# A change to a kernel

A Trainium2 kernel in raw Bass. Each change is traced through the code before it is run; then its result is given, and at the end why.

## The inputs

From the reference program:

~~~python
D_MODEL = 1024
BATCH = 1
SEQ = 512
DEPTH = 2
HEAD_DIM = 128
RET_HEADS = D_MODEL // (2 * HEAD_DIM)
RET_DK = HEAD_DIM
RET_DV = HEAD_DIM
HGRN_HEADS = D_MODEL // (2 * HEAD_DIM)
HGRN_DK = HEAD_DIM
HGRN_DV = HEAD_DIM
RET_WIDTH = RET_HEADS * RET_DV
HGRN_WIDTH = HGRN_HEADS * HGRN_DV
MIX_WIDTH = RET_WIDTH + HGRN_WIDTH
RET_QK_W = RET_HEADS * RET_DK
HGRN_QK_W = HGRN_HEADS * HGRN_DK
SPLIT_SIZES = (RET_QK_W, RET_QK_W, RET_WIDTH, RET_WIDTH,
               HGRN_QK_W, HGRN_QK_W, HGRN_WIDTH, HGRN_WIDTH)
IN_COLS = sum(SPLIT_SIZES)
D_FF = 2816
CONV_WIDTH = 3
CHUNK = 64
ROPE_BASE = 10000.0
EPS = 1e-6
N_MOD = 6
PLE_DIM = 256
HEAD_DIM_2 = 64
N_Q_HEADS = 16
N_KV_HEADS = 4
Q_PER_KV = N_Q_HEADS // N_KV_HEADS
WINDOW = 128
BLOCK = 128
ROPE_THETA = 10000.0
ATT_Q = N_Q_HEADS * HEAD_DIM_2
ATT_KV = N_KV_HEADS * HEAD_DIM_2
RW_HEADS = 16
RW_HEAD = 64
RW_DIM = RW_HEADS * RW_HEAD
DECAY_RANK = 64
ICLR_RANK = 64
GATE_RANK = 160
FFN_DIM = 2816
CONV_W = 3
def setup_inputs(seed=0):
    out = dict(first_inputs(seed))
    for name, value in second_inputs(seed + 1).items():
        if name != "x":
            out[name + "_2"] = value
    return out
def setup_inputs(seed=0):
    import zlib
    import numpy as np
    out = dict(_drawn_inputs(seed))
    spreads = {}
    factors = {'ret_norm_w': 6.259,
     'hgrn_norm_w': 5.295,
     'hgrn_lb_logits': 8.0,
     'norm2_w': 2.92,
     'conv_b': 8.0,
     'att_sinks_2': 4.739,
     'rw_gn_b_2': 4.947,
     'conv_b_2': 4.929}
    for name, (base, spread) in spreads.items():
        noise = np.random.default_rng([zlib.crc32(name.encode()), seed]).standard_normal(out[name].shape)
        drawn = base * np.exp(spread * noise) if base else spread * noise
        out[name] = __import__('jax').numpy.asarray(drawn.astype(out[name].dtype))
    for name, factor in factors.items():
        out[name] = (out[name] * factor).astype(out[name].dtype)
    return out
~~~

## The kernel

This version passes the check below. Parts that the changes do not touch are left out, as marked.

~~~python
from contextlib import ExitStack
import numpy as np
import concourse.bass as bass
from concourse import mybir
F32 = mybir.dt.float32
F32R = mybir.dt.float32r
I32 = mybir.dt.int32
ALU = mybir.AluOpType
ACT = mybir.ActivationFunctionType
AX = mybir.AxisListType
P = 128
D = 1024
S = 512
KD = D // P
# ... lines 15 to 21 left out
        self.eng, self.own, self.count, self.last = eng, own, 0, None
    def do(self, ins, signal=None):
        if signal is None:
            self.count += 1
            signal = (self.own, self.count)
        ins.then_inc(signal[0], 1)
        self.last = signal
        return signal
    def settle(self):
        if self.last is not None:
            self.eng.wait_ge(*self.last)
class Stage:
    def __init__(self, run, ctx, tag):
        self.run, self.nc, self.ctx, self.tag, self.sems = run, run.nc, ctx, tag, []
# ... lines 36 to 42 left out
    def sem(self, name):
        s = self.nc.alloc_semaphore(name=f"{self.tag}_{name}")
        self.sems.append(s)
        return s
# ... lines 47 to 74 left out
        before = sum(p[2] < end for p in self.pieces)
# ... lines 76 to 83 left out
        src, _, _, before, _ = self.pieces[n]
# ... lines 85 to 120 left out
class Weights:
# ... lines 122 to 165 left out
    def project_tokens(self, pe, outs, hh, hl, u, cols, hi_ready=None, lo_ready=None, after=None):
        s = self.take(pe)
        nk = D // cols
        for j in range(nk):
            k, b = u * nk + j, slice(s + j * cols, s + (j + 1) * cols)
# ... lines 171 to 180 left out
                mm = pe.matmul(out, hl[:, k, a], self.hi[:, b], start=False, stop=k == KD - 1)
            if j == nk - 1:
                mm.then_inc(self.ring.used, 1)
            if after is not None:
                after(k)
    def project_group(self, pe, outs, hh, hl, edge):
        for h in range(2):
            at = [self.take(pe) for _ in outs]
            for j in range(4):
                k = 4 * h + j
                edge.wait(pe, "hi", k + 1)
                for s, out in zip(at, outs):
                    a = slice(s + j * P, s + (j + 1) * P)
                    pe.matmul(out, self.hi[:, a], hh[:, k, :], start=k == 0, stop=False)
                    pe.matmul(out, self.lo[:, a], hh[:, k, :], start=False, stop=False)
                edge.wait(pe, "lo", k + 1)
                for s, out in zip(at, outs):
                    a = slice(s + j * P, s + (j + 1) * P)
                    mm = pe.matmul(out, self.hi[:, a], hl[:, k, :], start=False, stop=k == KD - 1)
                    if j == 3:
                        mm.then_inc(self.ring.used, 1)
class Edge:
    SUMS = {"sq": 8, "acc": 7, "sum": 1, "r": 1}
    TWICE = {"sq": 16, "acc": 14, "sum": 2, "r": 2}
    KINDS = {"first": {**SUMS, "xn": 8, "hi": 8, "h": 8, "lo": 8},
             "plain": {**SUMS, "x": 8, "xn": 8, "hi": 8, "h": 8, "lo": 8},
             "final": {**TWICE, "x": 16, "hi": 8, "lo": 8},
             "post": {**TWICE, "x": 8, "hi": 8, "lo": 8},
             "bare": {**SUMS, "x": 8, "hi": 8, "lo": 8},
             "last": {**SUMS, "x": 8},
             "again": {"xn": 8, "hi": 8, "lo": 8}}
    def __init__(self, run, kind):
        self.run, self.sems, self.base = run, run.edge_sems, dict(run.edge_base)
        for name, n in self.KINDS[kind].items():
            run.edge_base[name] += n
    def wait(self, eng, name, n):
        eng.wait_ge(self.sems[name], self.base[name] + n)
    def sig(self, name, n):
        return self.sems[name], self.base[name] + n
    def hi_ready(self, pe):
        return lambda k: self.wait(pe, "hi", k + 1)
    def lo_ready(self, pe):
        return lambda k: self.wait(pe, "lo", k + 1)
    def act_square(self, st, k, src, part=0):
        if k >= 2:
            self.wait(st.eng, "acc", 7 * part + k - 1)
        st.settle()
        st.do(st.eng.activation(self.run.w[:, k % 2, :], src, ACT.Square), self.sig("sq", 8 * part + k + 1))
    def dve_acc(self, st, k, part=0):
        acc, w = self.run.acc, self.run.w[:, k % 2, :]
        self.wait(st.eng, "sq", 8 * part + k + 1)
        st.settle()
        if k == 0:
            ins = st.eng.tensor_copy(acc[:, :], w)
        else:
            ins = st.eng.tensor_tensor(acc[:, :], acc[:, :], w, ALU.add)
        st.do(ins, self.sig("acc", 7 * part + k + 1))
    def pe_sum(self, pe, part=0):
        bank, ones = self.run.banks[6], self.run.ones
        self.wait(pe, "acc", 7 * part + 7)
        pe.matmul(bank[:, :], ones[:, :], self.run.acc[:, :], start=True, stop=False)
        self.wait(pe, "sq", 8 * part + 8)
        pe.matmul(bank[:, :], ones[:, :], self.run.w[:, 1, :], start=False, stop=True)\
            .then_inc(self.sems["sum"], 1)
    def act_ready(self, st):
        st.settle()
        st.do(st.eng.activation(self.run.spare[:, 0:1], self.run.eps[:, 0:1], ACT.Ln))
    def act_rstd(self, st, part=0):
        run = self.run
        self.wait(st.eng, "sum", part + 1)
        st.settle()
# ... lines 252 to 265 stand in the diff
                                           run.hh[:, k - 1, :].bitcast(F32), ALU.subtract), self.sig("lo", k))
    def act_affine(self, st, k, scale, shift):
        run = self.run
        w = run.w[:, k % 3, :]
        self.wait(st.eng, "xn", k + 1)
        st.do(st.eng.activation(run.hh[:, k, :], w, ACT.Identity, scale=scale[:, k:k + 1], bias=shift[:, k:k + 1]),
              self.sig("hi", k + 1))
        st.settle()
        st.do(st.eng.activation(w, w, ACT.Identity, scale=scale[:, k:k + 1], bias=shift[:, k:k + 1]),
              self.sig("h", k + 1))
    def dve_add(self, st, k, y, gain):
        run = self.run
        if k == 0:
            self.wait(st.eng, "r", 1)
        st.settle()
        st.do(st.eng.tensor_tensor(y, y, run.rstd[:, :], ALU.mult))
        st.settle()
        st.do(st.eng.scalar_tensor_tensor(out=run.x[:, k, :], in0=y, scalar=gain[:, k:k + 1], in1=run.x[:, k, :],
                                          op0=ALU.mult, op1=ALU.add), self.sig("x", k + 1))
    def dve_final(self, st, k, gain):
        run = self.run
        if k == 0:
            self.wait(st.eng, "r", 1)
        st.settle()
        st.do(st.eng.scalar_tensor_tensor(out=run.x[:, k, :], in0=run.x[:, k, :], scalar=gain[:, k:k + 1],
                                          in1=run.rstd[:, :], op0=ALU.mult, op1=ALU.mult), self.sig("x", 8 + k + 1))
    def act_high(self, st, k, scale, after=0):
        run = self.run
        self.wait(st.eng, "x", after + k + 1)
        st.settle()
        st.do(st.eng.activation(run.hh[:, k, :], run.x[:, k, :], ACT.Identity,
                                scale=1.0 if scale is None else scale[:, k:k + 1]), self.sig("hi", k + 1))
    def dve_low(self, st, k, scale):
        run = self.run
        self.wait(st.eng, "hi", k + 1)
        st.settle()
        hh, x = run.hh[:, k, :].bitcast(F32), run.x[:, k, :]
        if scale is None:
            ins = st.eng.tensor_tensor(run.hl[:, k, :], x, hh, ALU.subtract)
        else:
            ins = st.eng.scalar_tensor_tensor(out=run.hl[:, k, :], in0=x, scalar=scale[:, k:k + 1], in1=hh,
                                              op0=ALU.mult, op1=ALU.subtract)
        st.do(ins, self.sig("lo", k + 1))
    def dve_again(self, st, scale):
        run = self.run
        for k in range(KD + 1):
            if k < KD:
                st.settle()
                st.do(st.eng.tensor_tensor(run.w[:, k % 3, :], run.x[:, k, :], run.rstd[:, :], ALU.mult),
                      self.sig("xn", k + 1))
            if k:
                self.wait(st.eng, "hi", k)
                st.settle()
                st.do(st.eng.scalar_tensor_tensor(out=run.hl[:, k - 1, :], in0=run.w[:, (k - 1) % 3, :],
                                                  scalar=scale[:, k - 1:k], in1=run.hh[:, k - 1, :].bitcast(F32),
                                                  op0=ALU.mult, op1=ALU.subtract), self.sig("lo", k))
    def act_again_one(self, st, k, scale):
        run = self.run
        self.wait(st.eng, "xn", k + 1)
        st.settle()
        st.do(st.eng.activation(run.hh[:, k, :], run.w[:, k % 3, :], ACT.Identity, scale=scale[:, k:k + 1]),
              self.sig("hi", k + 1))
class Ada:
    def __init__(self, sc, run, sources, slots=2, raw=None, rows=2):
        self.run, self.src, self.SLOTS = run, sources, slots
        self.raw = sc.sb("ada_raw", [P, slots, 2, S]) if raw is None else raw
        self.ROWS, self.rows = rows, sc.sb("ada_rows", [P, rows, S])
        self.loaded = [sc.sem(f"ada_loaded{i}") for i in range(slots)]
        self.added, self.used = sc.sem("ada_added"), sc.sem("ada_used")
        self.steps, self.groups = len(sources), len(sources) // 4
    def load(self, sp, d):
# ... lines 337 to 361 left out
A_COLS = {"norm1": 8, "norm2": 8, "ret_w": 4, "hgrn_w": 4, "lb0": 4, "lb1": 4, "lsel": 1, "ada_b": 48,
# ... lines 363 to 367 left out
def offsets(cols):
    at, out = 0, {}
    for name, n in cols.items():
# ... lines 371 to 379 left out
        self.run = run
# ... lines 381 to 386 left out
    def op(self, st, ins, signal=None):
# ... lines 388 to 427 left out
def prologue(run, io, edge, nxt):
    with ExitStack() as ctx:
        sc = Stage(run, ctx, "pro")
# ... lines 431 to 439 left out
        banks = run.banks
        @block.sync
        def _(sp):
            def load(g, d):
                sp.dma_start(raw[:, 4 * g + d, :, :], io["ada"][0, g, d]).then_inc(ada_in[4 * g + d], 16)
            sp.dma_start(c_raw[:, :], io["c"]).then_inc(c_in, 16)
            for d in range(2):
                load(2, d)
                load(0, d)
            sp.dma_start(run.x[:, :, :], io["x"]).then_inc(x_in, 16)
            sp.dma_start(run.ones[:, :], io["ones"]).then_inc(first_in, 16)
            sp.dma_start(run.par_a[:, 0, :], io["a_par"][0]).then_inc(first_in, 16)
            for d in range(2, 4):
                load(2, d)
                load(0, d)
            for d in range(4):
                load(3, d)
                load(1, d)
            sp.dma_start(run.eye[:, :], io["eye"]).then_inc(run.const_in, 16)
            sp.dma_start(run.par_b[:, 0, :], io["b_par"][0]).then_inc(run.const_in, 16)
            for l in range(1, DEPTH):
                sp.dma_start(run.par_a[:, l, :], io["a_par"][l]).then_inc(run.const_in, 16)
                sp.dma_start(run.par_b[:, l, :], io["b_par"][l]).then_inc(run.const_in, 16)
            sp.dma_start(run.final_w[:, :], io["final_w"]).then_inc(run.const_in, 16)
            sp.wait_ge(run.const_in, run.CONSTS)
            sc.leave(sp)
        @block.gpsimd
        def _(pool):
            pool.wait_ge(ada_in[5], 16)
        @block.scalar
        def _(act):
            st = Steps(act, own_a)
            act.wait_ge(c_in, 16)
            st.do(act.activation(e[:, :], c_raw[:, :], ACT.Exp, scale=-1.0), (c_exp, 1))
            act.wait_ge(x_in, 16)
            for k in range(KD):
                edge.act_square(st, k, run.x[:, k, :])
            edge.act_ready(st)
            edge.act_rstd(st)
            for i in range(2):
                act.wait_ge(lines_made, i + 1)
                st.settle()
                st.do(act.activation(lines[0:1, i, :], banks[4 + i][0:1, :], ACT.Copy), (lines_kept, i + 1))
                nxt.first_pieces(st, i + 1)
            st.settle()
            sc.leave(act)
        @block.vector
        def _(dve):
            st = Steps(dve, own_v)
            for i, value in enumerate((EPS, 10.0 * float(np.log(2.0)), GN_EPS, 0.5)):
                st.do(dve.memset(run.eps[:, i:i + 1], value))
            dve.wait_ge(c_in, 16)
            dve.wait_ge(c_exp, 1)
            st.do(dve.tensor_scalar(e[:, :], e[:, :], 1.0, None, ALU.add))
            st.settle()
            st.do(dve.reciprocal(e[:, :], e[:, :]))
            st.settle()
            st.do(dve.tensor_tensor(run.c_act[:, :], c_raw[:, :], e[:, :], ALU.mult), (c_made, 1))
            for g in range(2):
                for d in range(4):
                    if g == 0 and d == 2:
                        for k in range(KD - 1):
                            edge.dve_acc(st, k)
                    dve.wait_ge(ada_in[4 * g + d], 16)
                    for j in range(2):
                        k, w = 2 * d + j, raw[:, 4 * g + d, j, :]
                        st.settle()
                        if k == 0:
                            ins = dve.tensor_scalar(rows[:, g, :], w, run.c_act[:, 0:1], None, ALU.mult)
                        else:
# ... lines 510 to 515 stand in the diff
            st.do(dve.tensor_tensor(run.mods[:, 0, 0:16], banks[7][:, 0:16],
                                    run.par_a[:, 0, A_AT["ada_b"][0]:A_AT["ada_b"][0] + 16], ALU.add))
            st.settle()
            sc.leave(dve)
        @block.tensor
        def _(pe):
            def line(i):
                for k in range(KD):
                    d = 4 * (2 + i) + k // 2
                    pe.wait_ge(ada_in[d], 16)
                    mm = pe.matmul(banks[4 + i][0:1, :], run.c_act[:, k:k + 1], raw[:, d, k % 2, :], start=k == 0,
                                   stop=k == KD - 1)
                mm.then_inc(lines_made, 1)
            def columns(g, row, one):
                for j in range(4):
                    mm = pe.matmul(banks[7][:, 4 * g + j:4 * g + j + 1], row[:, j * P:(j + 1) * P], one, start=True, stop=True)
                return mm
            pe.wait_ge(c_made, 1)
            line(0)
            pe.wait_ge(first_in, 32)
            edge.pe_sum(pe)
            line(1)
            for g in range(2):
                pe.wait_ge(lines_kept, g + 1)
                columns(2 + g, lines[0:1, g, :], run.ones[0:1, 0:1])
                pe.wait_ge(rows_made, g + 1)
                mm = columns(g, rows[:, g, :], run.ones[:, 0:1])
            mm.then_inc(cols_made, 1)
            sc.leave(pe)
def units_ma(io, l):
    units = [(io["a_wv"][l, g, u], D) for g in range(2) for u in range(4)]
    units += [(io["a_wh"][l, g, n], D) for g in range(2) for n in range(12)]
    return whole_units(units + [(io["a_wo"][l, n], D) for n in range(KD)])
def mixer_a(run, io, l, ws, edge, after, nxt):
    with ExitStack() as ctx:
        sc = Stage(run, ctx, f"ma{l}")
        x, banks, mods, par = run.x, run.banks, run.mods, run.par_a[:, l, :]
        hh, hl = run.hh, run.hl
        mh, ml = sc.sb("m_hi", [P, KD, S], F32R), sc.sb("m_lo", [P, KD, S], F32R)
        first_out = 8 + 24
        ada = Ada(sc, run, [io["ada"][0, g, d] for g in range(4, 12) for d in range(4)]) if l == 0 else None
        cos, sin = sc.sb("cos", [P, S]), sc.sb("sin", [P, S])
        decay = sc.sb("decay", [P, HEADS, S])
        masks = sc.sb("masks", [P, LEVELS, P], I32)
        reset = sc.sb("reset", [P, S])
        raw, sw = sc.sb("raw", [P, 2, S]), sc.sb("sw", [P, 2, S])
        rot = sc.sb("rot", [P, 2, 2, S])
        gate = sc.sb("gate", [P, 2, S])
        v_tok = sc.sb("v_tok", [P, 2, 4, S])
        kept = sc.sb("kept", [P, 1280])
        osq, orstd, merged = run.w[:, 0, :], run.w[:, 1, :], run.w[:, 2, :]
        sg, rs = run.rstd, run.acc
        hset = sc.sb("hset", [P, 3, S])
        omlb = sc.sb("omlb", [P, HEADS])
        lbt = sc.sb("lbt", [P, HEADS])
        lbw = sc.sb("lbw", [P, 2, HEADS])
        eb = run.spare[:, 2:4]
        cum = [hset[:, 0, :], rot[:, 0, 1, :]]
        kin = [hset[:, 1, :], rot[:, 1, 0, :]]
        qin = [hset[:, 2, :], rot[:, 1, 1, :]]
        ez, ln_a, ln_b = rot[:, 0, 0, :], cos, sin
        diff, qk = raw, sw
        kx, qx = decay[:, 0, :], decay[:, 1, :]
        ek, eq = decay[:, 2, 0:384], decay[:, 3, 0:384]
        near, far = kept[:, 0:512], kept[:, 512:1280]
        const_in = sc.sem("const_in")
        par_made = sc.sem("par_made")
        v_used = sc.sem("v_used")
        p_free = sc.sem("p_free")
        sw_in = [sc.sem("sw_in0"), sc.sem("sw_in1")]
        rot_made, sg_made, sg_used = sc.sem("rot_made"), sc.sem("sg_made"), sc.sem("sg_used")
        lbd_made, lbe_made, merged_made = sc.sem("lbd_made"), sc.sem("lbe_made"), sc.sem("merged_made")
        s_made, m_made = sc.sem("s_made"), sc.sem("m_made")
        o_made, o_free = sc.sem("o_made"), sc.sem("o_free")
        sq_made, sum_made, six_free, r_made = sc.sem("sq_made"), sc.sem("sum_made"), sc.sem("six_free"), sc.sem("r_made")
        mm_made = sc.sem("mm_made")
        ez_made, ezc_made, z_made = sc.sem("ez_made"), sc.sem("ezc_made"), sc.sem("z_made")
        b_made, kin_made = sc.sem("b_made"), sc.sem("kin_made")
        d_made, e_made, qk_made = sc.sem("d_made"), sc.sem("e_made"), sc.sem("qk_made")
        l_made, l_free = sc.sem("l_made"), sc.sem("l_free")
        ex_made, fx_made, far4_made, far6_made, far_kept = (sc.sem("ex_made"), sc.sem("fx_made"), sc.sem("far4_made"),
                                                            sc.sem("far6_made"), sc.sem("far_kept"))
        own_a, own_v = sc.sem("act_own"), sc.sem("dve_own")
        block = run.block
        EARLY = 8
        def ada_at(d):
            return (d - EARLY) // 2
        def cols(name):
            return par[:, A_AT[name][0]:A_AT[name][1]]
        def col(name, i):
            return par[:, A_AT[name][0] + i:A_AT[name][0] + i + 1]
        @block.sync
        def _(sp):
            sc.enter_and_clear(sp)
            sp.dma_start(cos[:, :], io["a_cos"]).then_inc(const_in, 16)
            sp.dma_start(sin[:, :], io["a_sin"]).then_inc(const_in, 16)
            sp.dma_start(decay[:, :, :], io["a_decay"]).then_inc(const_in, 16)
            sp.dma_start(masks[:, :, :], io["a_masks"]).then_inc(const_in, 16)
            sp.dma_start(reset[:, :], io["a_reset"]).then_inc(const_in, 16)
            for d in range(ada.steps if ada else 0):
                ada.load(sp, d)
            sc.leave(sp)
        @block.scalar
        def _(act):
            st = Steps(act, own_a)
            def silu_parts(i, dst):
                st.settle()
                st.do(act.activation(dst, banks[i % 2][:, :], ACT.Copy))
                if sg_count[0]:
                    act.wait_ge(sg_used, sg_count[0])
                st.settle()
                st.do(act.activation(sg[:, :], banks[i % 2][:, :], ACT.Tanh, scale=0.5), (p_free, i + 1))
                st.settle()
                st.do(act.activation(sg[:, :], sg[:, :], ACT.Identity, scale=0.5, bias=run.eps[:, 3:4]),
                      (sg_made, sg_count[0] + 1))
                sg_count[0] += 1
            sg_count = [0]
            def exps(h, levels):
                for li in levels:
                    g = 7 * h + li - 1
                    act.wait_ge(d_made, g + 1)
                    st.do(act.activation(diff[:, g % 2, :], diff[:, g % 2, :], ACT.Exp), (e_made, g + 1))
            def far_exps(h):
                b = cum[h % 2]
                act.wait_ge(b_made, h + 1)
                if h:
                    act.wait_ge(fx_made, h)
                for c in range(3):
                    st.settle()
                    st.do(act.activation(ek[:, c * P:(c + 1) * P], b[:, c * P:(c + 1) * P], ACT.Exp, scale=-1.0,
                                         bias=b[:, c * P + P - 1:c * P + P]))
                st.settle()
                st.do(act.activation(eq[:, :], b[:, P:S], ACT.Exp))
                st.settle()
                st.do(act.activation(eb[:, :], b[:, 2 * P - 1:3 * P:P], ACT.Exp), (ex_made, h + 1))
            def far_keep(h):
                act.wait_ge(far4_made, h + 1)
                act.wait_ge(o_made, HEADS + h)
                st.settle()
                st.do(act.activation(far[:, 0:512], banks[4][:, :], ACT.Copy))
                act.wait_ge(far6_made, h + 1)
                st.settle()
                st.do(act.activation(far[:, 512:768], banks[6][:, 0:256], ACT.Copy), (six_free, 5 + 2 * h))
            def forget_rates(h):
                if h == 0:
                    act.wait_ge(par_made, 1)
                act.wait_ge(ezc_made, h + 1)
                st.settle()
                st.do(act.activation(ln_a[:, :], ez, ACT.Ln, scale=lbt[:, h:h + 1], bias=1.0))
                st.settle()
                st.do(act.activation(ln_b[:, :], ez, ACT.Ln, bias=1.0))
                st.settle()
                st.do(act.activation(rs[:, :], ln_b[:, :], ACT.Exp, scale=-1.0), (z_made, h + 1))
            def squares(H):
                act.wait_ge(o_made, H + 1)
                st.settle()
                st.do(act.activation(osq[:, :], banks[5][:, :], ACT.Square), (sq_made, H + 1))
            def head_rstd(H):
                act.wait_ge(sum_made, H + 1)
                if H:
                    act.wait_ge(o_free, H)
                st.settle()
                st.do(act.activation(orstd[:, :], banks[6][:, :], ACT.Ln, scale=1.0 / P, bias=run.eps[:, 0:1]),
                      (six_free, H + 1 if H < HEADS else 2 * H - 2))
                st.settle()
                st.do(act.activation(orstd[:, :], orstd[:, :], ACT.Exp, scale=-0.5), (r_made, H + 1))
            if l:
                edge.act_rstd(st)
            for k in range(KD):
                edge.act_affine(st, k, run.scale, mods[:, l, 0:8])
                if k == 1:
                    ws.first_pieces(st, ws.head)
            sc.enter(act)
            act.wait_ge(lbd_made, 1)
            st.do(act.activation(lbw[:, :, :], lbw[:, :, :], ACT.Exp), (lbe_made, 1))
            for n in range(8):
                ws.high(st, n + 1)
                if n % 4 == 3:
                    act.wait_ge(*ws.done(n + 1))
                    for t in range(4):
                        st.settle()
                        st.do(act.activation(v_tok[:, n // 4, t, :], banks[2 + t][:, :], ACT.Copy),
                              (v_used, 4 * (n // 4) + t + 1))
            for G in range(9):
                J = G - 1
                for u in range(3):
                    i = 3 * G + u
                    if G < 8 or u == 0:
                        ws.high(st, 8 + i + 1)
                    if 0 <= J < 4:
                        if u == 1:
                            squares(J)
                        if u == 2:
                            head_rstd(J)
                    if J >= 4:
                        h = J - 4
                        if u == 0:
                            exps(h, [3, 4])
                            far_exps(h)
                            exps(h, [5])
                        if u == 1:
                            exps(h, [6, 7])
                        if u == 2:
                            far_keep(h)
                            squares(J)
                            if G < 8:
                                exps(G - 4, [1, 2])
                            head_rstd(J)
                    if u == 1 and 4 <= G < 8:
                        forget_rates(G - 4)
                    if G == 8:
                        continue
                    act.wait_ge(*ws.done(8 + i + 1))
                    if u == 2:
                        if G >= 2:
                            act.wait_ge(mm_made, G - 1)
                        silu_parts(i, gate[:, G % 2, :])
                    elif G < 4:
                        j = 2 * G + u
                        if j >= 2:
                            act.wait_ge(rot_made, j - 1)
                        st.do(act.activation(raw[:, u, :], banks[i % 2][:, :], ACT.Copy), (p_free, i + 1))
                        st.settle()
                        act.dma_start(sw[0:64, u, :], raw[64:128, u, :]).then_inc(sw_in[u], 16)
                        act.dma_start(sw[64:128, u, :], raw[0:64, u, :]).then_inc(sw_in[u], 16)
                    elif u == 0:
                        h = G - 4
                        if h:
                            act.wait_ge(kin_made, h)
                        st.settle()
                        st.do(act.activation(ez, banks[i % 2][:, :], ACT.Exp, scale=-1.0), (p_free, i + 1))
                    else:
                        silu_parts(i, qin[(G - 4) % 2])
                        if G == 4:
                            exps(0, [1, 2])
            for n in range(KD):
                ws.high(st, first_out + n + 1)
                if n == KD - 1:
                    after.act_ready(st)
                after.wait(act, "x", n + 1)
                after.act_square(st, n, x[:, n, :])
                if 0 < n < KD - 1:
# ... lines 758 to 762 left out
        def _(pe):
# ... lines 764 to 880 left out
            for n in range(2, KD):
                after.wait(pe, "x", n - 1)
# ... lines 883 to 886 left out
        def lower_bounds(st):
            dve = st.eng
            for i in range(2):
                st.settle()
                st.do(dve.tensor_copy(lbw[:, i, :], cols(f"lb{i}")))
# ... lines 892 to 948 left out
            st.do(dve.tensor_tensor(sw[:, u, :], sw[:, u, :], sin[:, :], ALU.mult))
            st.settle()
            st.do(dve.tensor_tensor(r, r, sw[:, u, :], ALU.add), (rot_made, 2 * h + u + 1))
        def forget(st, h, i):
            dve = st.eng
            dve.wait_ge(p_free, i + 1)
            st.settle()
            st.do(dve.tensor_scalar(ez, ez, float(np.exp(np.float32(43.0))), None, ALU.min), (ezc_made, h + 1))
        def forget_sums(st, h):
            dve = st.eng
            dve.wait_ge(z_made, h + 1)
            st.settle()
            st.do(dve.tensor_tensor(ln_a[:, :], ln_a[:, :], ln_b[:, :], ALU.subtract))
            st.settle()
            st.do(dve.tensor_tensor_scan(cum[h % 2], reset[:, :], ln_a[:, :], 0.0, ALU.mult, ALU.add),
                  (b_made, h + 1))
            st.settle()
            st.do(dve.scalar_tensor_tensor(out=kin[h % 2], in0=ez, scalar=omlb[:, h:h + 1], in1=rs[:, :],
                                           op0=ALU.mult, op1=ALU.mult), (kin_made, h + 1))
        def halves(ap, s):
            v = ap.rearrange("p (n two s) -> p n two s", two=2, s=s)
            return v[:, :, 0, :], v[:, :, 1, :]
        def sub(st, h, li):
            dve, s, g = st.eng, 1 << (li - 1), 7 * h + li - 1
            left, right = halves(cum[h % 2], s)
            dl, dr = halves(diff[:, g % 2, :], s)
            end = left[:, :, s - 1:s].broadcast_to(list(left.shape))
            st.settle()
            st.do(dve.tensor_tensor(dl, end, left, ALU.subtract))
            st.settle()
            st.do(dve.tensor_tensor(dr, right, end, ALU.subtract), (d_made, g + 1))
        def mul(st, h, li):
            dve, s, g = st.eng, 1 << (li - 1), 7 * h + li - 1
            dl, dr = halves(diff[:, g % 2, :], s)
            ql, qr = halves(qk[:, g % 2, :], s)
            dve.wait_ge(e_made, g + 1)
            st.settle()
            st.do(dve.tensor_tensor(ql, halves(kin[h % 2], s)[0], dl, ALU.mult))
            st.settle()
            st.do(dve.tensor_tensor(qr, halves(qin[h % 2], s)[1], dr, ALU.mult), (qk_made, g + 1))
        def keep_level(st, h, li):
            dve, f = st.eng, 8 * h + li
            dve.wait_ge(l_made, f + 1)
            out = near.rearrange("p (c i) -> p c i", c=4)
            src = banks[2 + f % 2][:, :].rearrange("p (c i) -> p c i", c=4)
            st.settle()
            if li == 0:
                dve.wait_ge(o_made, HEADS + h)
                own = run.eye[:, :].unsqueeze(1).broadcast_to([P, 4, P])
                ins = dve.tensor_tensor(out, src, own, ALU.mult)
            else:
                own = masks[:, li - 1, :].unsqueeze(1).broadcast_to([P, 4, P])
                ins = dve.copy_predicated(out, own, src)
            st.do(ins, (l_free, f + 1))
        def far_muls(st, h):
            dve, k, q = st.eng, kin[h % 2], qin[h % 2]
            dve.wait_ge(ex_made, h + 1)
            if h:
                dve.wait_ge(far6_made, h)
            st.settle()
            st.do(dve.tensor_tensor(kx[:, 0:384], k[:, 0:384], ek[:, :], ALU.mult))
            st.settle()
            st.do(dve.tensor_tensor(qx[:, 0:256], q[:, 128:384], eq[:, 0:256], ALU.mult))
            st.settle()
            st.do(dve.tensor_tensor(qx[:, 384:512], q[:, 384:512], eq[:, 256:384], ALU.mult))
            st.settle()
            st.do(dve.tensor_scalar(kx[:, 384:512], kx[:, 0:128], eb[:, 0:1], None, ALU.mult))
            st.settle()
            st.do(dve.tensor_scalar(qx[:, 256:384], qx[:, 384:512], eb[:, 1:2], None, ALU.mult), (fx_made, h + 1))
        @block.vector
        def _(dve):
            st = Steps(dve, own_v)
# ... lines 1021 to 1027 stand in the diff
            st.do(dve.tensor_scalar(omlb[:, :], lbt[:, :], -1.0, 1.0, ALU.mult, ALU.add), (par_made, 1))
            for d in range(EARLY if ada else 0):
                ada.add(st, d)
            dve.wait_ge(const_in, 80)
            for G in range(9):
                J = G - 1
                h, j = G - 4, J - 4
                def ada_adds(u):
                    for d in range(ada.steps if ada else 0):
                        if ada_at(d) == 3 * G + u:
                            ada.add(st, d)
                if G < 4:
                    ada_adds(0)
                    if G:
                        mask_scores(st, J)
                    rotate(st, G, 0)
                    ada_adds(1)
                    rotate(st, G, 1)
                    ada_adds(2)
                    if G:
                        head_out(st, J, "ret_w", J)
                    times_sigmoid(st, gate[:, G % 2, :])
                    continue
                if G == 4:
                    mask_scores(st, J)
                    forget(st, h, 3 * G)
                else:
                    if G == 8:
                        head_out(st, J - 1, "hgrn_w", j - 1)
                    keep_level(st, j, 0)
                    if G == 5:
                        head_out(st, J - 1, "ret_w", J - 1)
                    elif G < 8:
                        head_out(st, J - 1, "hgrn_w", j - 1)
                    keep_level(st, j, 1)
                    mul(st, j, 3)
                    keep_level(st, j, 2)
                    mul(st, j, 4)
                    times_sigmoid(st, gate[:, J % 2, :])
                    sub(st, j, 5)
                    keep_level(st, j, 3)
                    mul(st, j, 5)
                    sub(st, j, 6)
                    if G < 8:
                        forget(st, h, 3 * G)
                    keep_level(st, j, 4)
                    mul(st, j, 6)
                    sub(st, j, 7)
                    keep_level(st, j, 5)
                    mul(st, j, 7)
                    far_muls(st, j)
                    keep_level(st, j, 6)
                    keep_level(st, j, 7)
                if G < 8:
                    forget_sums(st, h)
                    times_sigmoid(st, qin[h % 2])
                    sub(st, h, 1)
                    sub(st, h, 2)
                    mul(st, h, 1)
                    mul(st, h, 2)
                    sub(st, h, 3)
                    sub(st, h, 4)
                else:
                    head_out(st, J, "hgrn_w", j)
            if ada:
                dve.wait_ge(ada.used, ada.groups)
                st.settle()
                at = A_AT["ada_b"][0]
                st.do(dve.tensor_tensor(mods[:, 0, 16:48], banks[7][:, 0:32], par[:, at + 16:at + 48], ALU.add))
            for n in range(KD):
                if n:
# ... lines 1099 to 1101 left out
                st.do(dve.scalar_tensor_tensor(out=x[:, n, :], in0=banks[n % 2][:, :], scalar=mods[:, l, 16 + n:17 + n],
                                               in1=x[:, n, :], op0=ALU.mult, op1=ALU.add), after.sig("x", n + 1))
# ... lines 1104 to 1107 left out
def ffn_a(run, io, l, ws, edge, after, nxt):
    with ExitStack() as ctx:
        sc = Stage(run, ctx, f"fa{l}")
        x, banks, mods, par = run.x, run.banks, run.mods, run.par_a[:, l, :]
# ... lines 1112 to 1141 left out
        def _(act):
# ... lines 1143 to 1166 left out
            for n in range(KD):
# ... lines 1168 to 1171 left out
                after.wait(act, "x", n + 1)
# ... lines 1173 to 1176 left out
        def _(pe):
# ... lines 1178 to 1187 left out
            for n in range(KD):
                if n >= 2:
                    after.wait(pe, "x", n - 1)
# ... lines 1191 to 1198 left out
        def _(dve):
# ... lines 1200 to 1203 left out
            edge.dve_norm(st)
# ... lines 1205 to 1248 left out
            for n in range(KD):
# ... lines 1250 to 1253 left out
                st.do(dve.scalar_tensor_tensor(out=x[:, n, :], in0=banks[4 + n % 2][:, :],
                                               scalar=mods[:, l, 40 + n:41 + n], in1=x[:, n, :],
                                               op0=ALU.mult, op1=ALU.add), after.sig("x", n + 1))
# ... lines 1257 to 1269 left out
def sigmoid_steps(st, dst, src, signal, half, bias=0.0, free=None):
    act = st.eng
    st.settle()
    st.do(act.activation(dst, src, ACT.Tanh, scale=0.5, bias=bias), free)
    st.settle()
    st.do(act.activation(dst, dst, ACT.Identity, scale=0.5, bias=half), signal)
# ... lines 1276 to 1287 left out
def attention_b(run, io, l, ws, edge, again, nxt, mixed):
    with ExitStack() as ctx:
        sc = Stage(run, ctx, f"at{l}")
# ... lines 1291 to 1402 left out
        def _(pe):
# ... lines 1404 to 1446 left out
            for h in range(2):
                at = [ws.take(pe) for _ in range(3)]
                for j in range(4):
                    k = 4 * h + j
                    tile, cols = slice(j * P, (j + 1) * P), slice(at[2] + j * 256, at[2] + (j + 1) * 256)
                    edge.wait(pe, "hi", k + 1)
# ... lines 1453 to 1456 left out
                    for t in range(4):
                        a = slice(t * P, (t + 1) * P)
                        pe.matmul(banks[2 + t][:, 0:256], hh[:, k, a], ws.hi[:, cols], start=k == 0, stop=False)
                        pe.matmul(banks[2 + t][:, 0:256], hh[:, k, a], ws.lo[:, cols], start=False, stop=False)
                    edge.wait(pe, "lo", k + 1)
# ... lines 1462 to 1466 left out
                    for t in range(4):
                        a = slice(t * P, (t + 1) * P)
                        mm = pe.matmul(banks[2 + t][:, 0:256], hl[:, k, a], ws.hi[:, cols], start=False, stop=k == KD - 1)
# ... lines 1470 to 1473 left out
            for n in range(4, 20):
                i = n - 2
                if i == 3:
                    edge.wait(pe, "r", 2)
                    for t in range(4):
                        mm = pe.matmul(banks[6][:, t:t + 1], run.rstd[0:1, t * P:(t + 1) * P], run.ones[0:1, 0:1],
# ... lines 1480 to 1502 left out
        def _(dve):
# ... lines 1504 to 1543 left out
            edge.wait(dve, "r", 2)
            st.settle()
            st.do(dve.tensor_tensor(cos[:, :], run.b_cos[:, :], run.rstd[:, :], ALU.mult))
            st.do(dve.tensor_tensor(sin[:, :], run.b_sin[:, :], run.rstd[:, :], ALU.mult))
# ... lines 1548 to 1564 left out
            def scale_gate(m):
                dve.wait_ge(*ws.done(13 + m))
                st.settle()
                st.do(dve.tensor_tensor(mixed[:, m, :], bank_of(10 + m)[:, :], run.rstd[:, :], ALU.mult), (gs_made, m + 1))
# ... lines 1569 to 1591 left out
def rwkv_b(run, io, l, ws, again, nxt, y_all, y_hi, y_lo, gate):
    with ExitStack() as ctx:
        sc = Stage(run, ctx, f"rw{l}")
# ... lines 1595 to 1608 left out
        odd = [sc.sb(f"{n}1", [P, S]) for n in kinds[:-1]] + [run.rstd]
# ... lines 1610 to 1615 left out
        const_in, low_in, par_made = sc.sem("const_in"), [sc.sem("low_in0"), sc.sem("low_in1")], sc.sem("par_made")
# ... lines 1617 to 1677 left out
        def _(pe):
# ... lines 1679 to 1802 left out
            again.wait(pe, "lo", KD)
# ... lines 1804 to 1860 left out
        def _(act):
            st = Steps(act, own_a)
            def do(*args, signal=None, **how):
                st.settle()
                st.do(act.activation(*args, **how), signal)
# ... lines 1866 to 1879 left out
            def rstd(p):
                do(yq[:, :], yq[:, :], ACT.Exp, scale=-0.5, signal=(yr_made, p + 1))
            sc.enter(act)
            act.wait_ge(par_made, 1)
# ... lines 1884 to 1908 left out
            for p in range(PAIRS):
# ... lines 1910 to 1912 left out
                if p:
                    decays(p)
                    if p >= 2:
                        log_var(p - 2)
                        rstd(p - 2)
# ... lines 1918 to 1968 left out
            for m in range(KD):
# ... lines 1970 to 1978 left out
                if m == 1:
                    log_var(PAIRS - 2)
                    rstd(PAIRS - 2)
                if m == 6:
                    log_var(PAIRS - 1)
                    rstd(PAIRS - 1)
# ... lines 1985 to 1987 left out
        def _(dve):
            st = Steps(dve, own_v)
            def do(ins, signal=None):
                st.do(ins, signal)
                st.settle()
# ... lines 1993 to 2027 left out
            do(dve.tensor_scalar(halves[:, 8:16], par[:, B_AT["a0"][0]:B_AT["a0"][1]], 0.5, None, ALU.mult),
               (par_made, 1))
# ... lines 2030 to 2156 left out
def mix_b(run, io, l, ws, edge, nxt, mixed, gate, yh, yl, mh):
    with ExitStack() as ctx:
        sc = Stage(run, ctx, f"mx{l}")
# ... lines 2160 to 2166 left out
        scale = par[:, B_AT["norm_ffn_pre"][0]:B_AT["norm_ffn_pre"][1]]
# ... lines 2168 to 2218 left out
        def _(dve):
# ... lines 2220 to 2232 left out
            for m in range(KD):
                if m:
                    edge.dve_acc(st, m - 1)
                edge.wait(dve, "sq", m + 1)
# ... lines 2237 to 2249 left out
def ffn_b(run, io, l, ws, edge, after, nxt):
    with ExitStack() as ctx:
        sc = Stage(run, ctx, f"fb{l}")
# ... lines 2253 to 2307 left out
        def _(dve):
            st = Steps(dve, own_v)
            def do(ins, signal=None):
                st.do(ins, signal)
                st.settle()
            sc.enter(dve)
            do(dve.memset(a_in[:, :, 0:2], 0.0))
            edge.wait(dve, "r", 2)
# ... lines 2316 to 2323 left out
            for n in range(2 * KF):
                b = n % 4
                dve.wait_ge(*ws.done(n + 1))
                do(dve.tensor_tensor(a_in[:, b, 2:S + 2], banks[n % 4][:, :], run.rstd[:, :], ALU.mult), (a_free, n + 1))
# ... lines 2328 to 2335 left out
            for m in range(KD):
                if m:
                    after.dve_acc(st, m - 1)
                after.wait(dve, "sq", m + 1)
# ... lines 2340 to 2351 left out
def ple_b(run, io, l, ws, edge, after, nxt):
    with ExitStack() as ctx:
        sc = Stage(run, ctx, f"pl{l}")
# ... lines 2355 to 2357 left out
        sig = sc.sb("sig", [P, 2, S])
# ... lines 2359 to 2364 left out
        scale = run.par_b[:, 1, at[0]:at[1]]
        @block.sync
        def _(sp):
            sc.enter_and_clear(sp)
            if nxt is None:
                for k in range(KD):
                    after.wait(sp, "x", k + 1)
# ... lines 2372 to 2375 left out
        def _(act):
# ... lines 2377 to 2396 left out
            for m in range(KD):
# ... lines 2398 to 2402 left out
                st.do(act.activation(sig[:, m % 2, :], banks[4 + m % 2][:, :], ACT.Tanh, scale=0.5), (g_free, m + 1))
# ... lines 2404 to 2456 left out
        def _(dve):
            st = Steps(dve, own_v)
            sc.enter(dve)
            for m in range(KD):
                dve.wait_ge(g_free, m + 1)
                st.settle()
                st.do(dve.scalar_tensor_tensor(out=ge[:, m, :], in0=sig[:, m % 2, :], scalar=1.0, in1=ge[:, m, :],
# ... lines 2464 to 2478 left out
        sc = Stage(run, ctx, "fn")
# ... lines 2480 to 2482 left out
        scale = run.par_b[:, 0, at[0]:at[1]]
# ... lines 2484 to 2522 left out
class Run:
    CONSTS = 16 * (1 + 2 * DEPTH)
    def __init__(self, nc, ctx, block):
# ... lines 2526 to 2528 left out
        def sem(name):
            return ctx.enter_context(nc.semaphore(name))
        self.sb, self.sem = sb, sem
        self.banks = [ctx.enter_context(nc.psum_tensor(f"bank{i}", [P, 512], F32)) for i in range(8)]
        self.x = sb("x", [P, KD, S])
        self.c_act, self.mods = sb("c_act", [P, KD]), sb("mods", [P, DEPTH, 48])
        self.scale, self.final_w = sb("scale", [P, KD]), sb("final_w", [P, KD])
# ... lines 2536 to 2540 left out
        self.w, self.acc, self.rstd = sb("w", [P, 3, S]), sb("acc", [P, S]), sb("rstd", [P, S])
        self.b_cos = sb("b_cos", [P, S])
        self.left, self.cleared, self.const_in = sem("left"), sem("cleared"), sem("const_in")
        self.edge_sems = {n: sem(f"edge_{n}_made") for n in ("x", "sq", "acc", "sum", "r", "xn", "hi", "h", "lo")}
# ... lines 2545 to 2563 left out
        run = Run(nc, ctx, block)
# ... lines 2565 to 2596 left out
def token_units(w, cols):
    *b, k, n = w.shape
    v = w.reshape(*b, k * cols // (D * P), D // cols, P, cols)
    return np.ascontiguousarray(np.swapaxes(v, -3, -2)).reshape(*b, k * cols // (D * P), P, D)
# ... lines 2601 to 2622 left out
def arrays_a(inp):
# ... lines 2624 to 2634 left out
    par = {"norm1": feature_cols(inp["norm1_w"]), "norm2": feature_cols(inp["norm2_w"]),
# ... lines 2636 to 2682 left out
def arrays_b(inp):
# ... lines 2684 to 2686 left out
    cols = np.concatenate([np.arange(64 * h, 64 * h + 64) for h in heads])
# ... lines 2688 to 2712 left out
    out = {
        "b_pos": np.broadcast_to(g["positions"].astype(np.int32), (P, S)),
        "b_wk": tiles(w[:, :, att_q:att_q + att_kv]), "b_wv": token_units(w[:, :, att_q + att_kv:at], 256),
        "b_wq": tiles(w[:, :, :att_q][:, :, cols]), "b_sink": np.broadcast_to(sink[:, None, :], (DEPTH, P, 32)),
        "b_wga": tiles(gates[:, :, :D]), "b_wgb": tiles(gates[:, :, D:]), "b_woa": tiles(g["w_o_att"][:, cols]),
# ... lines 2718 to 2729 left out
~~~

## The check

Each version is built for the chip and then run in the instruction-level simulator with its race detector on. The run must end, and the outputs must be finite and agree with the reference within bounds. A version can fail by a data race, a semaphore race, a deadlock, NaN or inf, wrong values, a read of memory that it has not written, or a refusal by the build. The simulator fills memory that was never written with NaN and refuses most reads of bytes that still belong to an earlier tile.

## Change 1, to the kernel above

~~~diff
--- before.py
+++ after.py
@@ -252,14 +252,18 @@
         st.do(st.eng.activation(run.rstd[:, :], run.banks[6][:, :], ACT.Ln, scale=1.0 / D, bias=run.eps[:, 0:1]))
         st.settle()
         st.do(st.eng.activation(run.rstd[:, :], run.rstd[:, :], ACT.Exp, scale=-0.5), self.sig("r", part + 1))
-    def dve_norm(self, st):
+    def dve_xn(self, st, k):
         run = self.run
-        self.wait(st.eng, "r", 1)
+        if k == 0:
+            self.wait(st.eng, "r", 1)
+        st.settle()
+        st.do(st.eng.tensor_tensor(run.w[:, k % 3, :], run.x[:, k, :], run.rstd[:, :], ALU.mult),
+              self.sig("xn", k + 1))
+    def dve_norm(self, st, ahead=0):
+        run = self.run
         for k in range(KD + 1):
-            if k < KD:
-                st.settle()
-                st.do(st.eng.tensor_tensor(run.w[:, k % 3, :], run.x[:, k, :], run.rstd[:, :], ALU.mult),
-                      self.sig("xn", k + 1))
+            if ahead <= k < KD:
+                self.dve_xn(st, k)
             if k:
                 self.wait(st.eng, "h", k)
                 st.do(st.eng.tensor_tensor(run.hl[:, k - 1, :], run.w[:, (k - 1) % 3, :],
@@ -510,6 +514,8 @@
                             ins = dve.scalar_tensor_tensor(out=rows[:, g, :], in0=w, scalar=run.c_act[:, k:k + 1],
                                                            in1=rows[:, g, :], op0=ALU.mult, op1=ALU.add)
                         st.do(ins, (rows_made, g + 1) if k == 7 else None)
+                    if g == 1 and d < 3:
+                        edge.dve_xn(st, d)
             dve.wait_ge(first_in, 32)
             dve.wait_ge(cols_made, 1)
             st.settle()
@@ -1021,7 +1027,7 @@
             st.do(dve.tensor_scalar(run.scale[:, :], mods[:, l, 8:16], 1.0, None, ALU.add))
             st.settle()
             st.do(dve.tensor_tensor(run.scale[:, :], run.scale[:, :], cols("norm1"), ALU.mult))
-            edge.dve_norm(st)
+            edge.dve_norm(st, 0 if l else 3)
             sc.enter(dve)
             lower_bounds(st)
             st.settle()
~~~

### Trace

1. The hunks in order.
 - Hunk 1 splits `dve_norm`. The new `dve_xn(st, k)` waits on `r` only at k == 0, then writes `run.w[:, k % 3, :]` from `run.x` and `run.rstd` and signals `xn` k + 1. `dve_norm(st, ahead=0)` calls it only for `ahead <= k < KD`.
 - Hunk 2, in the prologue's vector block, calls `edge.dve_xn(st, d)` for g == 1 and d = 0, 1, 2. It touches w slots 0, 1, 2 and `xn` 1 to 3.
 - Hunk 3, in `mixer_a`'s vector block, passes `ahead` = 3 at l = 0 and 0 at l = 1, after the two instructions that make `run.scale`.

2. Hunk 1 with ahead = 0, as in `ffn_a` and layer 1. Trip k = 0 waits `r` 1, settles, and writes w[0] with `xn` 1. Trip 3 writes w[0] with `xn` 4 after trip 1 waited `h` 1 and issued the hl[0] subtraction. Trip 8 has no xn, only hl[7]. Order and signals match the old loop.

3. Hunk 2: does the new wait on `r` in the vector queue close a cycle? At g = 1, d = 0 the vector engine stops at `self.wait(st.eng, "r", 1)`. That signal comes from `act_rstd`, which waits `sum` 1 from `pe_sum`. `pe_sum` waits `acc` 7 and `sq` 8. The accumulations ran at g == 0, d == 2, in `for k in range(KD - 1): edge.dve_acc(st, k)`, ahead of the new wait. PE reaches `pe_sum` after `c_made`, `line(0)` (transfers 8 to 11) and `first_in` 32. None of these needs the g = 1 row: `rows_made` 2 is waited on only later, in the `columns` loop. No cycle exists.

4. Are w[0], w[1], w[2] free when the prologue writes them? The squares use slots `k % 2`, so 0 and 1. Slot 0 is last read by `dve_acc` k = 6, and `pe_sum` waits `acc` 7. Slot 1 holds square 7, read by the second matmul, whose completion increments `sum`. The chain `sum` → `act_rstd` → `r` 1 orders both slots before `dve_xn(0)`. Slot 2 has no user in the printed prologue. `run.x` is covered too: the scalar engine waited `x_in` 16 before the squares, and `r` follows them. The operands are fp32 SBUF tensors, legal for the vector engine.

5. The Steps bookkeeping around the new instructions. After `dve_xn(st, 0)`, `st.last` is (`xn`, 1), and the next row step's `st.settle()` waits for it. The row signal `(rows_made, g + 1)` at k = 7 still falls at d = 3, where no xn is issued. Counts are intact.

6. Hunk 3 by hand at l = 0, ahead = 3. Trip 0 does nothing. Trip 1 waits `h` 1 and writes hl[0] with `lo` 1. Trip 2 waits `h` 2 and writes hl[1] with `lo` 2. Trip 3 calls `dve_xn(3)`, settles on `lo` 2, writes w[0] with `xn` 4, waits `h` 3, and writes hl[2]. The total on `xn` is 3 + 5 = 8, as in KINDS "first". Slot reuse is ordered, since both `h` 1 and `lo` 1 precede the overwrite of w[0]. The skipped `r` wait was made in the prologue on the same queue.

7. Moving `xn` 1 to 3 also moves what those signals stood for. Who consumes `xn`? `act_affine` does:
 `self.wait(st.eng, "xn", k + 1)` and then
 `activation(run.hh[:, k, :], w, ACT.Identity, scale=scale[:, k:k + 1], bias=shift[:, k:k + 1])`.
 `mixer_a` calls it as `edge.act_affine(st, k, run.scale, mods[:, l, 0:8])`. So each activation reads w, `run.scale` and `mods`, and `xn` is its only wait at its head. Does anything else order `run.scale` and `mods` before it?

8. The writers. `run.scale` is written by the vector engine in `mixer_a`: `tensor_scalar(run.scale[:, :], mods[:, l, 8:16], 1.0, None, ALU.add)`, then the multiplication by `cols("norm1")`. `mods[:, 0, 0:16]` is written at the very end of the prologue's vector block, after `dve.wait_ge(cols_made, 1)`. Before the change, the first `xn` came after both, because the xn instruction settled on the second `run.scale` write. Thus `xn` 1 carried the order for scale and shift. Now `xn` 1, 2 and 3 are raised during g = 1, before `cols_made` is even awaited.

9. The scalar queue between prologue and affine. It runs `act_rstd`, the two `lines_made` waits with their copies, `nxt.first_pieces(st, i + 1)`, `st.settle()` and `sc.leave(act)`. In `mixer_a`, `edge.act_rstd(st)` is under `if l:`, so at l = 0 the first instruction is `act_affine` k = 0. `sc.enter(act)` comes only after the affine loop. The bodies of `leave` and `first_pieces` are left out. Even if `leave` waited for the whole prologue, `run.scale` is produced afterwards, in the mixer's vector block. No printed wait on the scalar queue covers it. The Trainium architecture overview page of the Trainium skill says that engines run in parallel and synchronise only through semaphores, and that unsynchronised access to the same memory is a real hazard.

10. How it plays out in time. `lines_kept` 2 is signalled by the scalar engine's own last copy. PE then makes the columns for g = 1, raises `cols_made`, and the vector engine adds `mods` and then makes `run.scale` in two settled instructions. The scalar engine meanwhile needs only `first_pieces` before affine k = 0, whose `xn` 1 is already met. It can therefore read `run.scale[:, 0:1]` before its first write, along with `mods[:, 0, 0:1]`. The same holds for k = 1 and 2; from k = 3 on, `xn` 4 again follows the scale write. If `first_pieces` delays the scalar engine long enough, values come out right, but the read and the write stay unordered.

11. Weighing. Deadlock, slot reuse and counts close. The fault is that `act_affine` for k = 0 to 2 at layer 0 reads `run.scale` and `mods` with nothing ordering them after the vector writes. The missing order holds on every schedule, so the race detector should report it. A read of never-written scale, or NaN reaching `hh`, depends on timing and ranks below. The forecast is a data race on `run.scale` or `mods` between the scalar and vector engines.

Verdict before the run: it fails with a data race (chance of passing: 4 in 100).

### Result

The version read memory that it had not written, or went out of bounds.

~~~text
RuntimeError: Attempt to read data for sbuf tensor mods (id: 8) accessed memory that's uninitialized
~~~

## Trying a fix

Steps 7 to 10 found this fault: the uninitialized tensor `mods` (id 8) is the `shift` operand of `act_affine`. At layer 0 the scalar queue needs a wait on the second `run.scale` write, signalled as `own_v` 2, which also follows `mods`; early `xn` signals stay.

~~~diff
--- before.py
+++ after.py
@@ -688,4 +688,6 @@
             if l:
                 edge.act_rstd(st)
+            else:
+                act.wait_ge(own_v, 2)
             for k in range(KD):
                 edge.act_affine(st, k, run.scale, mods[:, l, 0:8])
~~~

The two `run.scale` instructions are the first steps on `own_v`, and the settled `mods` addition precedes them. The wait restores the order that `xn` 1 carried. The vector engine reaches them without any `h`, so no cycle forms. `own_v` already counts across `sc.enter(dve)`, so a clear should not touch it. Remaining risks are left-out aliases of w slot 2 in the prologue, and `lo` 1 and 2 now rising without a settle between them. Chance of passing: 86 in 100.

The patched version passed the check.

The pass bears out the missing order, and the early `xn` 1 to 3 stay. The patch cures the fault: the wait on `own_v` 2 covers both operands. It gives up only a start of the layer 0 affine ahead of the scale, which was never correct. The forecast's remark on what a clear touches rests on left-out bodies. The patched version was not run on a chip.

## Why change 1 failed

A wait covers only what its increment comes after, which follows from how semaphores order engines. Before the change, the first `xn` was issued after the settled steps on `mods` and `run.scale`, so the one wait in `act_affine` ordered all its operands.

A chip would be exposed too (not run): the Trainium skill's architecture overview says engines synchronise only through semaphores, so the affine could use leftover bytes as shift and scale.

The trace in hindsight. Steps 7 to 10 reached the cause, and step 10 even described the scalar engine reading before the first write. Step 11 then went wrong: "the race detector should report it. A read of never-written scale, or NaN reaching `hh`, depends on timing and ranks below."

It assumed without checking that a missing order is reported before the bad read. The printed code puts the prologue's write of `mods` columns 0 to 15 after `cols_made`, while `xn` 1 is raised at g == 1, d == 0. If the affine runs in that gap, as step 10 allows, its read comes before any write to those bytes, and the check refuses a read of memory never written.

Step 11 also named only `run.scale` for that outcome, although `mods` has the same exposure.

To carry over. When a signal is moved earlier, list everything that its waiters, and the instructions queued behind them, read or overwrite, and find what still orders each one's earlier writer or reader. If a read can come before the first write of the bytes it reads, expect that the unwritten-memory check may fire before a race report.
